# A change to a kernel

A Trainium2 kernel in raw Bass. Each change is traced through the code before it is run; then its result is given, and at the end why.

## The inputs

From the reference program:

~~~python
D_MODEL = 1024
BATCH = 1
SEQ = 512
DEPTH = 1
MEM_LEN = 256
EPS = 1e-6
HY_WIDTH = 768
HY_ORDER = 2
HY_SHORT = 3
HY_EMB = 33
HY_BANDS = (HY_EMB - 1) // 2
HY_FFN = 64
HY_FAST_PCT = 0.3
HY_SLOW_PCT = 1.5
HY_TARGET = 1e-2
FILTER_SCALE = 0.03
HEAD_DIM = 64
HEADS_PER_GROUP = 4
DIL_PAIRS = ((128, 1), (512, 4), (2048, 16))
N_GROUPS = len(DIL_PAIRS)
ATTN_HEADS = N_GROUPS * HEADS_PER_GROUP
ATTN_WIDTH = ATTN_HEADS * HEAD_DIM
ATTN_OUT = HEADS_PER_GROUP * HEAD_DIM
ROPE_THETA = 10000.0
IN_COLS = 3 * HY_WIDTH + 3 * ATTN_WIDTH
X_HEADS = 4
X_HEAD_DIM = 128
N_EXPERTS = 16
EC_FACTOR = 2
EXPERT_FF = 2048
kernel_name = "hybrid_hyena_dilated_attn_ec_moe_encoder"
_drawn_inputs = setup_inputs
def setup_inputs(seed: int = 0) -> dict:
    key = jax.random.key(seed)
    ks = jax.random.split(key, 36)
    f32 = jnp.float32
    D, W, F, E = D_MODEL, HY_WIDTH, EXPERT_FF, N_EXPERTS
    def nrm(k, shape, scale):
        return jax.random.normal(k, shape, f32) * scale
    return {
        "x": nrm(ks[0], (BATCH, SEQ, D), 1.0),
        "mem": nrm(ks[1], (BATCH, MEM_LEN, D), 1.0),
        "ln_mix_g": 1.0 + nrm(ks[2], (D,), 0.01),
        "w_in": nrm(ks[3], (D, IN_COLS), D ** -0.5),
        "hy_conv_w": nrm(ks[4], (HY_SHORT, 3 * W), HY_SHORT ** -0.5),
        "hy_conv_b": nrm(ks[5], (3 * W,), 0.02),
        "filt_w1": nrm(ks[6], (HY_EMB, HY_FFN), HY_EMB ** -0.5),
        "filt_b1": nrm(ks[7], (HY_FFN,), 0.02),
        "filt_freq1": 1.0 + nrm(ks[8], (HY_FFN,), 0.01),
        "filt_w2": nrm(ks[9], (HY_FFN, HY_FFN), HY_FFN ** -0.5),
        "filt_b2": nrm(ks[10], (HY_FFN,), 0.02),
        "filt_freq2": 1.0 + nrm(ks[11], (HY_FFN,), 0.01),
        "filt_w3": nrm(ks[12], (HY_FFN, 2 * HY_ORDER * W), FILTER_SCALE * HY_FFN ** -0.5),
        "hy_skip": nrm(ks[13], (HY_ORDER, W), 1.0),
        "w_up_hy": nrm(ks[14], (W, D), W ** -0.5),
        "w_up_attn": nrm(ks[15], (ATTN_OUT, D), ATTN_OUT ** -0.5),
        "w_gate": nrm(ks[16], (D, 2 * D), D ** -0.5),
        "b_gate": nrm(ks[17], (2 * D,), 0.01),
        "w_out": nrm(ks[18], (D, D), D ** -0.5),
        "ln_x_g": 1.0 + nrm(ks[19], (D,), 0.01),
        "ln_mem_g": 1.0 + nrm(ks[20], (D,), 0.01),
        "w_q_x": nrm(ks[21], (D, X_HEADS * X_HEAD_DIM), D ** -0.5),
        "w_kv_mem": nrm(ks[22], (D, 2 * X_HEADS * X_HEAD_DIM), D ** -0.5),
        "w_o_x": nrm(ks[23], (X_HEADS * X_HEAD_DIM, D), (X_HEADS * X_HEAD_DIM) ** -0.5),
        "ln_moe_g": 1.0 + nrm(ks[24], (D,), 0.01),
        "w_router": nrm(ks[25], (D, E), D ** -0.5),
        "w_e_gate": nrm(ks[26], (E, D, F), D ** -0.5),
        "w_e_up": nrm(ks[27], (E, D, F), D ** -0.5),
        "w_e_down": nrm(ks[28], (E, F, D), F ** -0.5),
        "ln_f_g": 1.0 + nrm(ks[29], (D,), 0.01),
    }
def setup_inputs(seed=0):
    import zlib
    import numpy as np
    out = dict(_drawn_inputs(seed))
    spreads = {}
    factors = {'ln_mix_g': 4.685,
     'filt_b1': 8.0,
     'filt_freq1': 8.0,
     'filt_b2': 8.0,
     'filt_freq2': 8.0,
     'b_gate': 8.0,
     'ln_x_g': 33.165,
     'ln_mem_g': 40.266,
     'ln_moe_g': 37.68,
     'ln_f_g': 34.326,
     'hy_conv_b': 4.111}
    for name, (base, spread) in spreads.items():
        noise = np.random.default_rng([zlib.crc32(name.encode()), seed]).standard_normal(out[name].shape)
        drawn = base * np.exp(spread * noise) if base else spread * noise
        out[name] = __import__('jax').numpy.asarray(drawn.astype(out[name].dtype))
    for name, factor in factors.items():
        out[name] = (out[name] * factor).astype(out[name].dtype)
    return out
~~~

## The kernel

This version passes the check below. Parts that the changes do not touch are left out, as marked.

~~~python
from contextlib import ExitStack
import concourse.bass as bass
from concourse import mybir
F32 = mybir.dt.float32
U32 = mybir.dt.uint32
ALU = mybir.AluOpType
ACT = mybir.ActivationFunctionType
AX = mybir.AxisListType
P = 128
SEQ = 512
NT = SEQ // P
D = 1024
KD = D // P
MEM = 256
MT = MEM // P
EPS = 1e-6
HW = 768
HC = HW // P
HYT = 3 * HC
FFN = 64
EMB = 33
SLOTS_PER_HEAD = 4
GROUPS = 3
# ... lines 24 to 26 left out
NE = 16
CAP = 2 * SEQ // NE
# ... lines 29 to 34 stand in the diff
TWO_PI = 6.283185307179586
# ... lines 36 to 38 left out
V_MIX, V_X, V_MEM, V_MOE, V_BG, V_CB, V_SKIP = 0, 8, 16, 24, 32, 48, 66
# ... lines 40 to 42 left out
def encoder_block(nc, x, mem, ln_mix_g, w_in, hy_conv_w, hy_conv_b, filt_w1, filt_b1, filt_freq1,
# ... lines 44 to 49 left out
    with ctx:
        def sb(name, shape, dt=F32):
            return ctx.enter_context(nc.sbuf_tensor(name, shape, dt))
        def sem(name):
            return ctx.enter_context(nc.semaphore(name))
        ring = sb("ring", [P, RING, 2048])
        xs = sb("xs", [P, NT, D])
        hT = sb("hT", [P, KD, SEQ])
        UT = sb("UT", [P, 9216])
        W = sb("W", [P, 16896])
        attnT = sb("attnT", [P, 2, SEQ])
        ident = sb("ident", [P, P])
        vrow = W[:, 16384:16640].rearrange("p (a d) -> p a d", a=2)
# ... lines 63 to 69 stand in the diff
        fw2 = UT[0:FFN, 576:640]
        farg = UT[0:FFN, 1024:1536]
        fk = UT[0:FFN, 1536:2048]
# ... lines 73 to 79 stand in the diff
        PTb = W[:, 13824:15360].rearrange("p (b k) -> p b k", b=2)
# ... lines 81 to 91 left out
        Kb = [[W[:, 4352 + 2048 * b + 512 * i:4864 + 2048 * b + 512 * i].rearrange("p (j c) -> p j c", j=2)
               for i in range(4)] for b in range(2)]
        Zb = [W[:, 8448 + 512 * i:8960 + 512 * i].rearrange("p (j c) -> p j c", j=2) for i in range(4)]
# ... lines 95 to 110 stand in the diff
        mhn = W[:, 11264:13312].rearrange("p (a d) -> p a d", a=MT)
        kxT = W[:, 13312:14336].rearrange("p (h t) -> p h t", h=XH)
        vx = W[:, 14336:15360].rearrange("p (b c) -> p b c", b=MT)
# ... lines 114 to 117 left out
        wua = UT[:, 3072:5120].rearrange("p (k c) -> p k c", k=2)
        hT_out = lambda a: hT[:, :, :].rearrange("p k t -> p (k t)")[:, a * D:(a + 1) * D]
# ... lines 120 to 128 left out
        gf = W[:, 11520:12544]
# ... lines 130 to 140 left out
        tval = W[:, 14688:14692]
# ... lines 142 to 151 stand in the diff
        chain = sem("dve_chain")
        pchain = sem("pool_chain")
        norms = {}
        for tag in ("mix", "mem", "xa", "moe", "fin"):
            norms[tag] = {n: sem(f"{tag}_{n}") for n in ("sq", "var", "sqrt", "scaled", "turned", "evA", "evV")}
        qkv_full, v_copied, roped, qk_turned, qk_copied = (sem(n) for n in (
            "qkv_full", "v_copied", "roped", "qk_turned", "qk_copied"))
# ... lines 159 to 161 left out
        hy_full, hy_centre, hy_conv = sem("hy_full"), sem("hy_centre"), sem("hy_conv")
        f_full, f_copied, f_sumdif, k_full, k_even, k_ready = (sem(n) for n in (
# ... lines 164 to 170 stand in the diff
            "sx_full", "sx_negmax", "sx_exp", "sx_norm", "px_turned", "px_copied", "ox_full", "ox_copied",
            "xo_full", "xo_added"))
        r_full, r_negmax, r_exp, r_aff, r_turned, r_affT, top_done, sel_turned, sel_cols, sel_bcast, pg_ready = (sem(n) for n in (
            "r_full", "r_negmax", "r_exp", "r_aff", "r_turned", "r_affT", "top_done", "sel_turned", "sel_cols",
            "sel_bcast", "pg_ready"))
        xe_full, xe_ready, ab_full, silu_done, hh_ready, hh_turned, hhT_ready, y_step, ye_ready, pt_ready, sc_full, sc_added = (sem(n) for n in (
            "xe_full", "xe_ready", "ab_full", "silu_done", "hh_ready", "hh_turned", "hhT_ready", "y_step",
            "ye_ready", "pt_ready", "sc_full", "sc_added"))
        out_written = sem("out_written")
        def cols(w, c0, k=KD, n=CW):
            return (lambda s: ring[:, s, 0:k * n].rearrange("p (k c) -> p k c", k=k),
                    w.rearrange("(k p) c -> p k c", p=P)[:, :, c0:c0 + n])
        chunks = []
        QKV0 = 3 * HW
        for g in range(GROUPS):
            for part in range(3):
                n = len(chunks)
                chunks.append(cols(w_in, QKV0 + part * AW + g * CW) + (qkv_full, 4 * (n + 1)))
# ... lines 189 to 198 stand in the diff
        KV_C = len(chunks)
        for j in range(4):
            chunks.append(cols(w_kv_mem, j * CW) + (kv_full, 2 * (j + 1)))
        QX_C = len(chunks)
        for j in range(2):
            chunks.append(cols(w_q_x, j * CW) + (qx_full, 2 * (j + 1)))
        XO_C = len(chunks)
        for j in range(2):
# ... lines 207 to 226 stand in the diff
                if part < 2:
                    w = (w_e_gate, w_e_up)[part]
                    src = w[e].rearrange("(k p) f -> p k f", p=P)[:, :, j * CW:(j + 1) * CW]
                    dst = dst.rearrange("p (k c) -> p k c", k=KD)
                else:
                    src = w_e_down[e, j * CW:(j + 1) * CW, :].rearrange("(k p) d -> p k d", p=P)
                    dst = dst.rearrange("p (k c) -> p k c", k=2)
                sp.dma_start(dst, src).then_inc(slot_loaded[slot(MOE_C + i)], 16)
            def freed_in_expert(i, base):
                j, part = i // 3, i % 3
                if part < 2:
# ... lines 238 to 246 stand in the diff
            with sp.Fori(1, NE) as e:
                for i in range(STEP):
                    if i < RING:
# ... lines 250 to 253 left out
            for a in range(NT):
                sp.wait_ge(norms["fin"]["scaled"], a + 1)
                sp.dma_start(out[0].rearrange("(m a) d -> m a d", a=NT)[:, a, :], hT_out(a)).then_inc(out_written, 16)
# ... lines 257 to 262 stand in the diff
            pool.dma_start(vrow[24:32, 0, :], ln_moe_g.rearrange("(k p) -> k p", p=P)).then_inc(ld_vec, 16)
            pool.dma_start(vrow[32:48, 0, :], b_gate.rearrange("(k p) -> k p", p=P)).then_inc(ld_vec, 16)
            pool.dma_start(vrow[48:66, 0, :], hy_conv_b.rearrange("(k p) -> k p", p=P)).then_inc(ld_vec, 16)
            pool.dma_start(vrow[66:78, 0, :], hy_skip.rearrange("o (k p) -> (o k) p", p=P)).then_inc(ld_vec, 16)
            pool.dma_start(vrow[0:54, 1, :], hy_conv_w.rearrange("s (k p) -> (s k) p", p=P)).then_inc(ld_vec, 16)
            pool.dma_start(wr[:, :, :], w_router.rearrange("(k p) e -> p k e", p=P)).then_inc(ld_wr, 16)
            pool.dma_start(rcos, c_rcos).then_inc(ld_rope, 16)
            pool.dma_start(rsin, c_rsin).then_inc(ld_rope, 16)
            pool.dma_start(masks, c_mask).then_inc(ld_mask, 16)
# ... lines 272 to 283 stand in the diff
                pool.wait_ge(ld_dec, 16 * (u + 1))
                pool.wait_ge(f_copied, 4 * (u + 1))
                if u >= 1:
                    pool.wait_ge(k_full, 4 * u)
# ... lines 288 to 299 left out
            pool.wait_ge(y_full, 2 * HC)
            pool.dma_start(mems, mem[0].rearrange("(m b) d -> m b d", b=MT)).then_inc(ld_mem, 16)
            pool.wait_ge(ox_full, XH)
            pool.wait_ge(xo_full, 8)
# ... lines 304 to 332 stand in the diff
            pe.wait_ge(s["scaled"], n)
            for k in range(KD):
                if k >= 4:
                    pe.wait_ge(s["evA" if k % 2 == 0 else "evV"], k // 2 - 1)
                for a in range(n):
                    mm = pe.transpose(ps[:, bank0 + k % 4, a * P:(a + 1) * P], src[:, a, k * P:(k + 1) * P], ident[:, :])
                mm.then_inc(s["turned"], 1)
        def norm_evac(eng, tag, dst, n, bank0, col, par):
            s = norms[tag]
            for k in range(par, KD, 2):
                eng.wait_ge(s["turned"], k + 1)
                src = ps[:, bank0 + k % 4, 0:n * P]
                if par == 0:
                    nc.scalar.activation(dst[:, k, :], src, ACT.Copy, scale=vcol[:, col + k:col + k + 1]).then_inc(s["evA"], 1)
                else:
                    nc.vector.tensor_scalar(dst[:, k, :], src, vcol[:, col + k:col + k + 1], None,
# ... lines 349 to 366 stand in the diff
                g, part = c // 3, c % 3
                for a in range(NT):
                    n = 4 * c + a
                    if part == 2:
                        act.wait_ge(qkv_full, n + 1)
                        nc.scalar.copy(vnat[:, a, g * CW:(g + 1) * CW], ps[:, n % 4, 0:CW]).then_inc(v_copied, 1)
# ... lines 373 to 381 stand in the diff
                                     scale=vcol[:, V_CW + HYT + m:V_CW + HYT + m + 1]).then_inc(hy_centre, 1)
            for p in range(16):
                act.wait_ge(s_negmax, p + 1)
                nc.scalar.activation(Sb[:, p % 2, :], Sb[:, p % 2, :], ACT.Exp, bias=st[:, 34 + p % 2:35 + p % 2],
                                     accum_out=st[:, 36 + p % 2:37 + p % 2]).then_inc(s_exp, 1)
# ... lines 387 to 396 left out
            def filter_copies(u):
                for d, dst in ((0, ff), (1, fb)):
                    for j in range(2):
                        i = 4 * u + 2 * d + j
                        act.wait_ge(f_full, i + 1)
                        if u >= 1 and d == 0 and j == 0:
                            act.wait_ge(k_full, 4 * u)
                        if u >= 1 and d == 1 and j == 0:
                            act.wait_ge(f_sumdif, u)
                        nc.scalar.copy(dst[:, 2 * j:2 * j + 2, :], ps[:, 4 + i % 4, :].rearrange(
                            "p (a c) -> p a c", a=2)).then_inc(f_copied, 1)
            def even_copies(full, base, bank0, bufs, done):
                for i in range(4):
                    act.wait_ge(full, base + i + 1)
                    nc.scalar.copy(bufs[i % 2][:, i // 2, :], ps[:, bank0 + i, 0:CH]).then_inc(done, 1)
# ... lines 412 to 443 stand in the diff
                    nc.scalar.copy(kxT[:, i, :], ps[:, 4 + i % 4, 0:MEM]).then_inc(kv_copied, 1)
                else:
                    j, b = (i - 4) // 2, i % 2
                    nc.scalar.copy(vx[:, b, j * CW:(j + 1) * CW], ps[:, 4 + i % 4, 0:CW]).then_inc(kv_copied, 1)
# ... lines 448 to 451 left out
            for h in range(XH):
                for a in range(NT):
# ... lines 454 to 457 left out
                    nc.scalar.activation(Px[:, h % 2, a, :], ps[:, 2 * (h % 2) + a // 2, (a % 2) * MEM:(a % 2 + 1) * MEM],
                                         ACT.Exp, bias=st[:, c:c + 1], scale=float(P) ** -0.5,
                                         accum_out=st[:, c + 8:c + 9]).then_inc(sx_exp, 1)
                act.wait_ge(px_turned, 2 * h + 2)
                if h >= 2:
                    act.wait_ge(ox_full, h - 1)
# ... lines 464 to 471 stand in the diff
                nc.scalar.activation(lg[:, a, :], ps[:, 4 + a, 0:NE], ACT.Exp, bias=st[:, 40 + a:41 + a],
                                     accum_out=st[:, 44 + a:45 + a]).then_inc(r_exp, 1)
            with act.Fori(0, NE) as e:
# ... lines 475 to 482 stand in the diff
                last = len(pairs) - 1
                for i, (l, r) in enumerate(pairs):
                    mm = pe.matmul(out_, l, r, start=i == 0, stop=i == last)
                return mm
# ... lines 487 to 492 left out
            norm_tensor(pe, "mix", hn, NT, 0)
# ... lines 494 to 507 left out
            for c in range(9):
                g, part = c // 3, c % 3
                arrived(pe, c)
                for a in range(NT):
# ... lines 512 to 525 left out
                    elif a == 0:
                        turn_heads(done)
# ... lines 528 to 544 stand in the diff
                if m % 2 == 0:
                    arrived(pe, HY_C + m // 2)
                if m >= 2:
                    pe.wait_ge(hy_conv, m - 1)
                c0 = (m % 2) * P
# ... lines 550 to 583 left out
            turn_attn(3)
# ... lines 585 to 590 stand in the diff
                        if u >= 1:
                            pe.wait_ge(k_ready, 4 * u)
                        elif i == 0:
                            pe.wait_ge(at_copied, NT)
                            pe.wait_ge(p_copied, 16)
                            pe.wait_ge(o_scaled, 16)
                        for s in range(2):
                            a = 2 * j + s
                            mm = pe.matmul(ps[:, 4 + i % 4, s * CH:(s + 1) * CH], h2T[:, a * P:(a + 1) * P], w3u[:, d, :],
                                           start=True, stop=True)
                        mm.then_inc(f_full, 1)
# ... lines 602 to 617 left out
            def filter_spectrum(u):
# ... lines 619 to 622 left out
                spectrum(u, 4, fs, ff, k_full, True)
# ... lines 624 to 644 stand in the diff
                    cs = slice(s * P, (s + 1) * P)
                    for par, (U_, V_) in enumerate(((Ue, Ve), (Uo, Vo))):
                        o_ = ps[:, s, :].rearrange("p (i q t) -> p i q t", i=2, q=2)[:, :, par, :]
                        pairs = []
                        for j in range(2):
                            for src, mat in ((U_, idftc), (V_, idfts)):
                                pairs.append((src[:, j, cs], mat[:, j, :].rearrange(
                                    "p (i q t) -> p i q t", i=2, q=2)[:, :, par, :]))
# ... lines 653 to 689 stand in the diff
                    i = 4 * j + a
                    if i >= 4:
                        pe.wait_ge(out_added, i - 3)
# ... lines 693 to 711 left out
            norm_tensor(pe, "xa", hn, NT, 0)
# ... lines 713 to 756 left out
            norm_tensor(pe, "moe", hn, NT, 0)
# ... lines 758 to 772 left out
            def gather(n):
                pe.wait_ge(pg_ready, n)
                for k in range(KD):
                    for a in range(NT):
                        mm = pe.matmul(ps[:, k // 4, (k % 4) * P:(k % 4 + 1) * P], hn[:, a, k * P:(k + 1) * P],
                                       Pg[:, a, :], start=a == 0, stop=a == NT - 1)
                mm.then_inc(xe_full, 1)
            def expert_pair(q, last):
                def gate_up(x, j):
# ... lines 782 to 788 stand in the diff
                                           wview(MOE_C + i + half)[:, k, :], start=k == 0, stop=k == KD - 1)
                    mm.then_inc(ab_full, 1)
                def down(x, j):
                    e = 2 * q + x
                    pe.wait_ge(hh_ready, e * FB + (j + 1))
                    for i in range(2):
                        mm = pe.matmul(ps[:, 2, (j % 2) * P + i * CAP:(j % 2) * P + (i + 1) * CAP], hh[:, j % 2, i * P:(i + 1) * P],
# ... lines 796 to 802 stand in the diff
                    w = wview(n, 2, D)
                    for i in range(2):
                        for row in range(2):
                            half = row ^ x
                            mm = pe.matmul(ps[CAP * row:CAP * row + CAP, 3, :], hhT[:, j % 2, i, :],
# ... lines 808 to 835 left out
        def _(dve):
            n = [0]
            def link(ins):
                n[0] += 1
                ins.then_inc(chain, 1)
                dve.wait_ge(chain, n[0])
# ... lines 842 to 853 left out
            nc.vector.tensor_copy(vcol[:, 0:V_ROWS], ps[:, 6, 0:V_ROWS]).then_inc(vec_ready, 1)
            nc.vector.tensor_copy(vcol[:, V_CW:V_COLS], ps[:, 7, 0:54]).then_inc(vec_ready, 1)
# ... lines 856 to 863 stand in the diff
            for g in range(GROUPS):
                for part in range(2):
# ... lines 866 to 932 left out
            def butterflies(base, full, even, bank0, B, done):
                for i in range(4):
# ... lines 935 to 941 left out
                    else:
                        link(nc.vector.tensor_tensor(B[3][:, j, :], odd, e_, ALU.subtract))
                        nc.vector.tensor_tensor(B[1][:, j, :], e_, odd, ALU.add).then_inc(done, 1)
            def products(u):
                Zp, Z1, Zq, Z2 = ZP
# ... lines 947 to 953 stand in the diff
                TT(t2, Zq, K2, ALU.mult)
                link(TT(t3, Z1, Kp, ALU.mult))
                link(TT(t1, t1, t3, ALU.add))
# ... lines 957 to 986 left out
            for u in range(2 * NU):
                butterflies(4 * u, z_full, z_even, 0, ZP, z_ready)
                products(u)
# ... lines 990 to 1001 stand in the diff
            for i in range(16):
                j, a = i // 4, i % 4
                dve.wait_ge(out_full, i + 1)
                dst = xs[:, a, j * CW:(j + 1) * CW]
# ... lines 1006 to 1012 stand in the diff
                    c = 40 + (h % 2) * 4 + a
# ... lines 1014 to 1024 left out
            for i in range(8):
                j, a = i // 4, i % 4
                dve.wait_ge(xo_full, i + 1)
# ... lines 1028 to 1034 stand in the diff
                link(nc.vector.tensor_reduce(st[:, 56 + a:57 + a], ps[:, 4 + a, 0:NE], AX.X, ALU.max))
                nc.vector.tensor_scalar(st[:, 40 + a:41 + a], st[:, 56 + a:57 + a], -1.0, None, ALU.mult).then_inc(r_negmax, 1)
# ... lines 1037 to 1098 left out
            with dve.Fori(0, NE // 2 - 1) as q:
# ... lines 1100 to 1109 stand in the diff
        "w_out", "ln_x_g", "ln_mem_g", "w_q_x", "w_kv_mem", "w_o_x", "ln_moe_g", "w_router", "w_e_gate",
# ... lines 1111 to 1157 left out
def kernel(**inputs):
# ... lines 1159 to 1169 left out
    for name, a in arrays.items():
        args.append(nc.dram_tensor(name, a.shape, _mybir.dt.from_np(a.dtype), kind="ExternalInput").ap())
    args.append(nc.dram_tensor("out_0_dram", (1, SEQ, D), F32, kind="ExternalOutput").ap())
# ... lines 1173 to 1175 left out
~~~

## The check

Each version is built for the chip and then run in the instruction-level simulator with its race detector on. The run must end, and the outputs must be finite and agree with the reference within bounds. A version can fail by a data race, a semaphore race, a deadlock, NaN or inf, wrong values, a read of memory that it has not written, or a refusal by the build. The simulator fills memory that was never written with NaN and refuses most reads of bytes that still belong to an earlier tile. The race detector takes semaphore waits and drains, with what follows from them, as order. Queue order serves between TensorE's matmuls and transposes, except in the row-tile case below; on another engine it does not order a compute instruction's write after an earlier compute instruction's read, whatever the distance. It also counts as data races, when nothing orders them, two engines on one PSUM bank and 32-partition quadrant, reads included; two matmuls from different row tiles of one tiling mode into one bank and quadrant; and two Pool instructions in which different Q7 cores both read or both write the same 16 partitions, the cores being counted from each operand's start partition. A wait on an engine's compute instruction covers its earlier compute instructions. Most reads of SBUF or PSUM bytes last written under another tensor's name are refused, padding included.

## Change 1, to the kernel above

~~~diff
--- before.py
+++ after.py
@@ -29,6 +29,7 @@
 FF = 2048
 CW = 256
 RING = 8
+RING0 = 3
 CH = 256
 NU = HW // CH
 FB = FF // CW
@@ -63,7 +64,7 @@
         vcol = sb("vcol", [P, V_COLS])
         st = sb("st", [P, 64])
         fcol = sb("fcol", [FFN, 4])
-        h2T = sb("h2T", [FFN, SEQ])
+        h2T = sb("h2T", [P, SEQ])
         uT = UT[:, :].rearrange("p (m t) -> p m t", t=SEQ)
         embT = UT[0:EMB, 0:512]
         fw1 = UT[0:EMB, 512:576]
@@ -73,7 +74,8 @@
         h1T = UT[0:FFN, 2048:2560]
         hn = W[:, 0:4096].rearrange("p (a d) -> p a d", a=NT)
         vnat = W[:, 0:3072].rearrange("p (a c) -> p a c", a=NT)
-        qT = W[:, 3072:6144].rearrange("p (g r t) -> p g r t", g=GROUPS, r=2)
+        spare = ring[:, RING0:RING, :].rearrange("p s c -> p (s c)")
+        qz = spare[:, 0:6144].rearrange("p (g h t) -> p g h t", g=GROUPS, h=SLOTS_PER_HEAD)
         kT = W[:, 6144:9216].rearrange("p (g r t) -> p g r t", g=GROUPS, r=2)
         masks = W[:, 9216:12288].rearrange("p (a k) -> p a k", a=NT)
         Sb = W[:, 12288:13824].rearrange("p (b k) -> p b k", b=2)
@@ -95,16 +97,16 @@
         ff = W[:, 10496:11520].rearrange("p (a c) -> p a c", a=NT)
         fb = W[:, 11520:12544].rearrange("p (a c) -> p a c", a=NT)
         fs = W[:, 12544:13568].rearrange("p (a c) -> p a c", a=NT)
-        znat = W[:, 13568:14592].rearrange("p (a c) -> p a c", a=NT)
+        gates = spare[:, 0:8192].rearrange("p (i t) -> p i t", i=2 * KD)
+        znat = spare[:, 8192:9216].rearrange("p (a c) -> p a c", a=NT)
         t1 = W[:, 13568:14080].rearrange("p (j c) -> p j c", j=2)
         t2 = W[:, 14080:14592].rearrange("p (j c) -> p j c", j=2)
         t3 = W[:, 14592:15104].rearrange("p (j c) -> p j c", j=2)
         dec = W[:, 15104:16128].rearrange("p (a c) -> p a c", a=NT)
-        w3u = W[0:FFN, 16128:16640].rearrange("p (d c) -> p d c", d=2)
+        w3u = W[:, 16128:16640].rearrange("p (d c) -> p d c", d=2)
         ZP = Zb
         EV = lambda B: (B[2], B[1])
         mixT = W[:, 0:4096].rearrange("p (m t) -> p m t", m=KD)
-        gs = W[:, 4096:6144].rearrange("p (b s t) -> p b s t", b=2, s=2)
         mt = W[:, 6144:7168].rearrange("p (s t) -> p s t", s=2)
         mems = W[:, 7168:9216].rearrange("p (a d) -> p a d", a=MT)
         mnT = W[:, 9216:11264].rearrange("p (k t) -> p k t", k=KD)
@@ -142,10 +144,12 @@
         ps = ctx.enter_context(nc.psum_tensor("ps", [P, 8, 512], F32))
         def psc(b0, b1, n):
             return ps[:, b0:b1, :].rearrange("p b c -> p (b c)")[:, 0:n]
-        ld_ident, ld_x, ld_vec, ld_filt, ld_rope, ld_mask = (sem(n) for n in (
-            "ld_ident", "ld_x", "ld_vec", "ld_filt", "ld_rope", "ld_mask"))
+        ld_ident, ld_vec, ld_filt, ld_rope, ld_mask = (sem(n) for n in (
+            "ld_ident", "ld_vec", "ld_filt", "ld_rope", "ld_mask"))
         ld_dft, ld_dec, ld_w3, ld_mem, ld_wr, ld_moe, ld_gf, ld_wua = (sem(n) for n in (
             "ld_dft", "ld_dec", "ld_w3", "ld_mem", "ld_wr", "ld_moe", "ld_gf", "ld_wua"))
+        ld_x = [sem(f"ld_x{a}") for a in range(NT)]
+        spare_zero, gate_full, gate_done = sem("spare_zero"), sem("gate_full"), sem("gate_done")
         slot_loaded = [sem(f"slot{i}_loaded") for i in range(RING)]
         vec_turned, vec_ready = sem("vec_turned"), sem("vec_ready")
         mlp_mm, mlp_arg, mlp_sin = sem("mlp_mm"), sem("mlp_arg"), sem("mlp_sin")
@@ -164,7 +168,7 @@
             "f_full", "f_copied", "f_sumdif", "k_full", "k_even", "k_ready"))
         z_turned, z_copied, z_full, z_even, z_ready, prod, y_full, z_new = (sem(n) for n in (
             "z_turned", "z_copied", "z_full", "z_even", "z_ready", "prod", "y_full", "z_new"))
-        mix_full, mix_gate, mix_done = sem("mix_full"), sem("mix_gate"), sem("mix_done")
+        mix_full, mix_done = sem("mix_full"), sem("mix_done")
         out_full, out_added = sem("out_full"), sem("out_added")
         kv_full, kv_copied, qx_full, qx_copied = (sem(n) for n in ("kv_full", "kv_copied", "qx_full", "qx_copied"))
         sx_full, sx_negmax, sx_exp, sx_norm, px_turned, px_copied, ox_full, ox_copied, xo_full, xo_added = (sem(n) for n in (
@@ -189,10 +193,12 @@
         HY_C = len(chunks)
         for j in range(HYT // 2):
             chunks.append(cols(w_in, j * CW) + (hy_full, 2 * (j + 1)))
+        GATE_C = len(chunks)
+        for j in range(KD):
+            chunks.append(cols(w_gate, j * CW) + (gate_full, 2 * (j + 1)))
         MIX_C = len(chunks)
         for j in range(4):
-            for w, c0, k in ((w_gate, j * CW, KD), (w_gate, D + j * CW, KD), (w_up_hy, j * CW, HC)):
-                chunks.append(cols(w, c0, k) + (mix_full, 2 * (j + 1)))
+            chunks.append(cols(w_up_hy, j * CW, HC) + (mix_full, 2 * (j + 1)))
         OUT_C = len(chunks)
         for j in range(4):
             chunks.append(cols(w_out, j * CW) + (out_full, 4 * (j + 1)))
@@ -207,20 +213,29 @@
             chunks.append(cols(w_o_x, j * 512, 4, 512) + (xo_full, 4 * (j + 1)))
         MOE_C = len(chunks)
         STEP = 3 * FB
+        assert MOE_C % RING0 == 0
         assert STEP % RING == 0
+        slots, loads, before = [], [], []
+        for n in range(MOE_C + 2 * RING):
+            k = n % RING0 if n < MOE_C else (n - MOE_C + RING0) % RING
+            earlier = [i for i in range(n) if slots[i] == k]
+            slots.append(k)
+            loads.append(len(earlier) + 1)
+            before.append(earlier[-1] if earlier else None)
         def slot(n):
-            return n % RING
+            return slots[n] if n < MOE_C else (n - MOE_C + RING0) % RING
+        def load_count(n):
+            if n < MOE_C + RING:
+                return loads[n]
+            return loads[MOE_C + (n - MOE_C) % RING] + (n - MOE_C) // RING
         def arrived(eng, n):
-            eng.wait_ge(slot_loaded[slot(n)], 16 * (n // RING + 1))
+            eng.wait_ge(slot_loaded[slot(n)], 16 * load_count(n))
         def wview(n, k=KD, c=CW):
             return ring[:, slot(n), 0:k * c].rearrange("p (k c) -> p k c", k=k)
         block = ctx.enter_context(nc.Block())
         @block.sync
         def _(sp):
-            for n, (dst, src, _, _) in enumerate(chunks):
-                if n >= RING:
-                    sp.wait_ge(chunks[n - RING][2], chunks[n - RING][3])
-                sp.dma_start(dst(slot(n)), src).then_inc(slot_loaded[slot(n)], 16)
+            sp.wait_ge(ld_x[NT - 1], 16)
             def expert_chunk(e, i):
                 j, part = i // 3, i % 3
                 dst = ring[:, slot(MOE_C + i), :]
@@ -238,9 +253,19 @@
                     sp.wait_ge(ab_full, base + j + 1)
                 else:
                     sp.wait_ge(y_step, base + j + 1)
-            for i in range(STEP):
+            for n, (dst, src, _, _) in enumerate(chunks):
+                if n >= RING0:
+                    sp.wait_ge(chunks[n - RING0][2], chunks[n - RING0][3])
+                sp.dma_start(dst(slot(n)), src).then_inc(slot_loaded[slot(n)], 16)
+                if n == OUT_C + RING0:
+                    sp.wait_ge(mix_done, KD)
+                    for i in range(RING - RING0):
+                        expert_chunk(0, i)
+            for i in range(RING - RING0, STEP):
                 if i < RING:
-                    sp.wait_ge(chunks[MOE_C - RING + i][2], chunks[MOE_C - RING + i][3])
+                    c = MOE_C - RING + i
+                    assert slot(c) == slot(MOE_C + i) and c + RING0 >= MOE_C
+                    sp.wait_ge(chunks[c][2], chunks[c][3])
                 else:
                     freed_in_expert(i - RING, 0)
                 expert_chunk(0, i)
@@ -257,6 +282,10 @@
             sp.wait_ge(out_written, 16 * NT)
         @block.gpsimd
         def _(pool):
+            nc.gpsimd.memset(spare[:, 0:6144], 0.0).then_inc(spare_zero, 1)
+            pool.wait_ge(spare_zero, 1)
+            nc.gpsimd.memset(h2T[FFN:P, :], 0.0).then_inc(spare_zero, 1)
+            pool.wait_ge(spare_zero, 2)
             pool.dma_start(vrow[0:8, 0, :], ln_mix_g.rearrange("(k p) -> k p", p=P)).then_inc(ld_vec, 16)
             pool.dma_start(vrow[8:16, 0, :], ln_x_g.rearrange("(k p) -> k p", p=P)).then_inc(ld_vec, 16)
             pool.dma_start(vrow[16:24, 0, :], ln_mem_g.rearrange("(k p) -> k p", p=P)).then_inc(ld_vec, 16)
@@ -272,12 +301,14 @@
             pool.wait_ge(at_copied, NT)
             for dst, src in ((dftc, c_dftc), (dfts, c_dfts), (dftsk, c_dftsk), (idftc, c_idftc), (idfts, c_idfts)):
                 pool.dma_start(dst, src).then_inc(ld_dft, 16)
+            nc.gpsimd.memset(w3u[FFN:P, :, :], 0.0).then_inc(spare_zero, 1)
+            pool.wait_ge(spare_zero, 3)
             w3v = filt_w3.rearrange("k (o d c) -> k o d c", o=2, d=2)
             for u in range(2 * NU):
                 o, th = u // NU, u % NU
                 if u >= 1:
                     pool.wait_ge(f_full, 4 * u)
-                pool.dma_start(w3u, w3v[:, o, :, th * CH:(th + 1) * CH]).then_inc(ld_w3, 16)
+                pool.dma_start(w3u[0:FFN, :, :], w3v[:, o, :, th * CH:(th + 1) * CH]).then_inc(ld_w3, 16)
                 if u >= 1:
                     pool.wait_ge(pchain, 4 * u)
                 pool.dma_start(dec, c_decay[:, :, th * CH:(th + 1) * CH]).then_inc(ld_dec, 16)
@@ -304,29 +335,41 @@
             pool.dma_start(iota, c_iota).then_inc(ld_moe, 16)
             pool.dma_start(tval, c_tval).then_inc(ld_moe, 16)
             pool.dma_start(gf, ln_f_g.partition_broadcast(P)).then_inc(ld_gf, 16)
+        def gate_tiles(u):
+            per = [3, 3, 3, 3, 2, 2]
+            return sum(per[:u]), sum(per[:u + 1])
         junk = UT[:, 5120:6144]
-        def norm_scalar(act, tag, src, n):
+        def norm_scalar(act, tag, src, n, pieces, ready):
             s = norms[tag]
-            for a in range(n):
-                if a >= 1:
-                    act.wait_ge(s["sq"], a)
-                nc.scalar.activation(junk, src[:, a, :], ACT.Square, accum_out=st[:, a:a + 1]).then_inc(s["sq"], 1)
+            w = D // pieces
+            for i in range(n * pieces):
+                j, a = i // n, i % n
+                ready(a, j)
+                if i >= 1:
+                    act.wait_ge(s["sq"], i)
+                c = a * pieces + j
+                nc.scalar.activation(junk[:, 0:w], src[:, a, j * w:(j + 1) * w], ACT.Square,
+                                     accum_out=st[:, c:c + 1]).then_inc(s["sq"], 1)
             act.wait_ge(s["var"], 1)
-            nc.scalar.activation(st[:, 12:12 + n], st[:, 8:8 + n], ACT.Sqrt).then_inc(s["sqrt"], 1)
-        def norm_vector(dve, link, tag, src, dst, n):
+            nc.scalar.activation(st[:, 20:20 + n], st[:, 16:16 + n], ACT.Sqrt).then_inc(s["sqrt"], 1)
+        def norm_vector(dve, link, tag, src, dst, n, pieces):
             s = norms[tag]
-            dve.wait_ge(s["sq"], n)
-            nc.vector.tensor_scalar(st[:, 8:8 + n], st[:, 0:n], 1.0 / D, EPS, ALU.mult, ALU.add).then_inc(s["var"], 1)
+            dve.wait_ge(s["sq"], n * pieces)
+            r, v, t = st[:, 24:24 + n], st[:, 16:16 + n], st[:, 28:28 + n]
+            if pieces > 1:
+                link(nc.vector.tensor_reduce(t, st[:, 0:n * pieces].rearrange("p (a j) -> p a j", a=n), AX.X, ALU.add))
+                nc.vector.tensor_scalar(v, t, 1.0 / D, EPS, ALU.mult, ALU.add).then_inc(s["var"], 1)
+            else:
+                nc.vector.tensor_scalar(v, st[:, 0:n], 1.0 / D, EPS, ALU.mult, ALU.add).then_inc(s["var"], 1)
             dve.wait_ge(s["sqrt"], 1)
-            r, v, t = st[:, 16:16 + n], st[:, 8:8 + n], st[:, 20:20 + n]
-            link(nc.vector.reciprocal(r, st[:, 12:12 + n]))
+            link(nc.vector.reciprocal(r, st[:, 20:20 + n]))
             link(nc.vector.tensor_tensor(t, r, r, ALU.mult))
             link(nc.vector.tensor_tensor(t, t, v, ALU.mult))
             link(nc.vector.tensor_scalar(t, t, -0.5, 1.5, ALU.mult, ALU.add))
             link(nc.vector.tensor_tensor(r, r, t, ALU.mult))
             if dst is not None:
                 for a in range(n):
-                    nc.vector.tensor_scalar(dst[:, a, :], src[:, a, :], st[:, 16 + a:17 + a], None,
+                    nc.vector.tensor_scalar(dst[:, a, :], src[:, a, :], st[:, 24 + a:25 + a], None,
                                             ALU.mult).then_inc(s["scaled"], 1)
         def norm_tensor(pe, tag, src, n, bank0):
             s = norms[tag]
@@ -349,18 +392,18 @@
                                             ALU.mult).then_inc(s["evV"], 1)
         @block.scalar
         def _(act):
-            act.dma_start(xs[:, :, :], x[0].rearrange("(m a) d -> m a d", a=NT)).then_inc(ld_x, 16)
+            for a in range(NT):
+                act.dma_start(xs[:, a, :], x[0].rearrange("(m a) d -> m a d", a=NT)[:, a, :]).then_inc(ld_x[a], 16)
             act.dma_start(ident[:, :], c_ident).then_inc(ld_ident, 16)
             act.dma_start(embT, c_embT).then_inc(ld_filt, 16)
             act.dma_start(fw1, filt_w1).then_inc(ld_filt, 16)
             act.dma_start(fw2, filt_w2).then_inc(ld_filt, 16)
             for i, v in enumerate((filt_b1, filt_freq1, filt_b2, filt_freq2)):
                 act.dma_start(fcol[:, i:i + 1], v.rearrange("(p o) -> p o", o=1)).then_inc(ld_filt, 16)
-            act.wait_ge(ld_x, 16)
-            norm_scalar(act, "mix", xs, NT)
+            norm_scalar(act, "mix", xs, NT, 1, lambda a, j: act.wait_ge(ld_x[a], 16))
             act.wait_ge(vec_ready, 2)
             norm_evac(act, "mix", hT, NT, 0, V_MIX, 0)
-            for i, dst in enumerate((h1T, h2T[:, :])):
+            for i, dst in enumerate((h1T, h2T[0:FFN, :])):
                 act.wait_ge(mlp_arg, i + 1)
                 nc.scalar.activation(dst, farg, ACT.Sin).then_inc(mlp_sin, 1)
             for c in range(9):
@@ -373,9 +416,13 @@
                     else:
                         m = 8 * g + 4 * part + a
                         act.wait_ge(qk_turned, m + 1)
-                        dst = (qT, kT)[part]
-                        nc.scalar.copy(dst[:, g, :, a * P:(a + 1) * P],
-                                       ps[:, 4 + m % 4, 0:2 * P].rearrange("p (r t) -> p r t", r=2)).then_inc(qk_copied, 1)
+                        src = ps[:, 4 + m % 4, 0:2 * P].rearrange("p (r t) -> p r t", r=2)
+                        if part == 0:
+                            act.wait_ge(spare_zero, 1)
+                            nc.scalar.copy(qz[0:64, g, 0:4:2, a * P:(a + 1) * P], src[0:64])
+                            nc.scalar.copy(qz[64:P, g, 1:4:2, a * P:(a + 1) * P], src[64:P]).then_inc(qk_copied, 1)
+                        else:
+                            nc.scalar.copy(kT[:, g, :, a * P:(a + 1) * P], src).then_inc(qk_copied, 1)
             def centre(m):
                 act.wait_ge(hy_full, m + 1)
                 nc.scalar.activation(uT[:, m, :], ps[:, m % 2, :], ACT.Identity, bias=vcol[:, V_CB + m:V_CB + m + 1],
@@ -412,32 +459,33 @@
             def z_copies(u):
                 o, th = u // NU, u % NU
                 if u >= 1:
-                    act.wait_ge(y_full, 2 * u)
+                    act.wait_ge(z_full, 4 * u)
                 for a in range(NT):
                     act.wait_ge(z_turned, 4 * u + a + 1)
                     nc.scalar.copy(znat[:, a, :], ps[:, a, 0:CH]).then_inc(z_copied, 1)
             filter_copies(0)
-            even_copies(k_full, 0, 4, [*EV(Kb[0])], k_even)
+            z_copies(0)
+            even_copies(k_full, 0, 4, EV(Kb[0]), k_even)
+            filter_copies(1)
             for u in range(2 * NU):
-                z_copies(u)
+                if u >= 1:
+                    act.wait_ge(prod, u)
                 even_copies(z_full, 4 * u, 0, EV(Zb), z_even)
                 if u + 1 < 2 * NU:
-                    filter_copies(u + 1)
                     if u >= 1:
                         act.wait_ge(y_full, 2 * u)
-                    even_copies(k_full, 4 * (u + 1), 4, [*EV(Kb[(u + 1) % 2])], k_even)
-            act.wait_ge(ld_mem, 16)
-            norm_scalar(act, "mem", mems, MT)
-            for m in range(KD):
-                for s in range(2):
-                    act.wait_ge(mix_full, m + 1)
-                    if m >= 2:
-                        act.wait_ge(mix_done, m - 1)
-                    nc.scalar.activation(gs[:, m % 2, s, :], ps[:, 4 * (m % 2) + s, :], ACT.Sigmoid,
-                                         bias=vcol[:, V_BG + 8 * s + m:V_BG + 8 * s + m + 1]).then_inc(mix_gate, 1)
+                    even_copies(k_full, 4 * (u + 1), 4, EV(Kb[(u + 1) % 2]), k_even)
+                for i in range(*gate_tiles(u)):
+                    act.wait_ge(gate_full, i + 1)
+                    nc.scalar.activation(gates[:, i, :], ps[:, 2 + i % 2, :], ACT.Sigmoid,
+                                         bias=vcol[:, V_BG + i:V_BG + i + 1]).then_inc(gate_done, 1)
+                if u + 1 < 2 * NU:
+                    z_copies(u + 1)
+                if u + 2 < 2 * NU:
+                    filter_copies(u + 2)
+            norm_scalar(act, "mem", mems, MT, 1, lambda a, j: act.wait_ge(ld_mem, 16))
             norm_evac(act, "mem", mnT, MT, 0, V_MEM, 0)
-            act.wait_ge(out_added, 16)
-            norm_scalar(act, "xa", xs, NT)
+            norm_scalar(act, "xa", xs, NT, 4, lambda a, j: act.wait_ge(out_added, 4 * j + a + 1))
             for i in range(8):
                 act.wait_ge(kv_full, i + 1)
                 if i < 4:
@@ -464,8 +512,7 @@
                 nc.scalar.copy(PTx[:, h % 2, :, :], ps[:, 4:6, :]).then_inc(px_copied, 1)
                 act.wait_ge(ox_full, h + 1)
                 nc.scalar.copy(oxT[:, h, :], ps[:, 6, :]).then_inc(ox_copied, 1)
-            act.wait_ge(xo_added, 8)
-            norm_scalar(act, "moe", xs, NT)
+            norm_scalar(act, "moe", xs, NT, 2, lambda a, j: act.wait_ge(xo_added, 4 * j + a + 1))
             norm_evac(act, "moe", hT, NT, 0, V_MOE, 0)
             for a in range(NT):
                 act.wait_ge(r_negmax, a + 1)
@@ -475,8 +522,8 @@
                 for j in range(FB):
                     act.wait_ge(ab_full, e * FB + (j + 1))
                     nc.scalar.activation(sil[:, j % 2, :], ps[0:CAP, j % 2, 0:CW], ACT.Silu).then_inc(silu_done, 1)
-            act.wait_ge(sc_added, NE * 4)
-            norm_scalar(act, "fin", xs, NT)
+            last = NE * 4 - 8
+            norm_scalar(act, "fin", xs, NT, 1, lambda a, j: act.wait_ge(sc_added, last + 2 * a + 2))
         @block.tensor
         def _(pe):
             def product(out_, pairs):
@@ -528,17 +575,16 @@
                         done += 1
             def scores(p):
                 a, h = p // 4, p % 4
-                r, q0 = h // 2, 64 * (h % 2)
+                r = h // 2
                 if p == 0:
                     pe.wait_ge(qk_copied, 24)
                     pe.wait_ge(v_copied, 12)
                     pe.wait_ge(roped, 24)
                 else:
                     pe.wait_ge(s_masked, p)
-                q = lambda g: qT[q0:q0 + 64, g, r, a * P:(a + 1) * P]
-                pe.matmul(ps[:, 2, :], q(0), kT[q0:q0 + 64, 0, r, :], start=True, stop=True)
+                pe.matmul(ps[:, 2, :], qz[:, 0, h, a * P:(a + 1) * P], kT[:, 0, r, :], start=True, stop=True)
                 for g in (1, 2):
-                    mm = pe.matmul(ps[:, 3, (g - 1) * P:g * P], q(g), kT[q0:q0 + 64, g, r, a * P:(a + 1) * P],
+                    mm = pe.matmul(ps[:, 3, (g - 1) * P:g * P], qz[:, g, h, a * P:(a + 1) * P], kT[:, g, r, a * P:(a + 1) * P],
                                    start=True, stop=True)
                 mm.then_inc(s_full, 1)
             def hyena_tile(m):
@@ -585,6 +631,8 @@
             hyena_tile(17)
             def filter_time(u):
                 pe.wait_ge(ld_w3, 16 * (u + 1))
+                if u == 0:
+                    pe.wait_ge(spare_zero, 3)
                 for d in range(2):
                     for j in range(2):
                         i = 4 * u + 2 * d + j
@@ -624,21 +672,33 @@
             def turn_z(u):
                 th = u % NU
                 if u < NU:
-                    pe.wait_ge(hy_conv, 18 if u == 0 else 18)
+                    pe.wait_ge(hy_conv, HYT)
                 else:
                     pe.wait_ge(z_new, 2 * (u - NU + 1))
+                if u >= 1:
+                    pe.wait_ge(z_ready, 4 * u)
+                    pe.wait_ge(gate_done, gate_tiles(u)[0])
                 for a in range(NT):
-                    if u >= 1 and a == 0:
-                        pe.wait_ge(z_new, 2 * u)
                     for s in range(2):
                         mm = pe.transpose(ps[:, a, s * P:(s + 1) * P], uT[:, 2 * th + s, a * P:(a + 1) * P], ident[:, :])
                     mm.then_inc(z_turned, 1)
+            def gate_tile(i):
+                if i % 2 == 0:
+                    arrived(pe, GATE_C + i // 2)
+                if i >= 2:
+                    pe.wait_ge(gate_done, i - 1)
+                c0 = (i % 2) * P
+                product(ps[:, 2 + i % 2, :], [(wview(GATE_C + i // 2)[:, k, c0:c0 + P], hT[:, k, :]) for k in range(KD)]
+                        ).then_inc(gate_full, 1)
             def z_spectrum(u):
                 pe.wait_ge(z_copied, 4 * (u + 1))
+                if u >= 1:
+                    pe.wait_ge(z_new, 2 * u)
                 spectrum(u, 0, znat, znat, z_full, False)
             def inverse(u):
                 pe.wait_ge(prod, u + 1)
-                pe.wait_ge(z_ready, 4 * (u + 1))
+                if u + 1 < 2 * NU:
+                    pe.wait_ge(z_copied, 4 * (u + 2))
                 Ue, Uo = Kb[u % 2][0], Kb[u % 2][2]
                 Ve, Vo = t3, t1
                 for s in range(2):
@@ -653,37 +713,39 @@
                         mm = product(o_, pairs)
                     mm.then_inc(y_full, 1)
             filter_time(0)
+            turn_z(0)
             filter_spectrum(0)
+            filter_time(1)
             for u in range(2 * NU):
-                turn_z(u)
                 z_spectrum(u)
                 if u + 1 < 2 * NU:
-                    filter_time(u + 1)
                     filter_spectrum(u + 1)
+                pe.wait_ge(z_ready, 4 * (u + 1))
+                for i in range(*gate_tiles(u)):
+                    gate_tile(i)
+                if u + 1 < 2 * NU:
+                    turn_z(u + 1)
                 inverse(u)
+                if u + 2 < 2 * NU:
+                    filter_time(u + 2)
             pe.wait_ge(z_new, 4 * NU)
             pe.wait_ge(k_ready, 8 * NU)
             pe.wait_ge(z_ready, 8 * NU)
+            pe.wait_ge(gate_done, 2 * KD)
             for m in range(KD):
                 j, c0 = m // 2, (m % 2) * P
-                c = MIX_C + 3 * j
                 if m == 0:
                     pe.wait_ge(ld_wua, 16)
                 if m % 2 == 0:
-                    for i in range(3):
-                        arrived(pe, c + i)
+                    arrived(pe, MIX_C + j)
                 if m >= 2:
                     pe.wait_ge(mix_done, m - 1)
-                b = 4 * (m % 2)
-                cs = slice(c0, c0 + P)
-                product(ps[:, b, :], [(wview(c)[:, k, cs], hT[:, k, :]) for k in range(KD)])
-                product(ps[:, b + 1, :], [(wview(c + 1)[:, k, cs], hT[:, k, :]) for k in range(KD)])
-                product(ps[:, b + 2, :], [(wview(c + 2, HC)[:, k, cs], uT[:, k, :]) for k in range(HC)])
-                product(ps[:, b + 3, :], [(wua[:, k, m * P:(m + 1) * P], attnT[:, k, :]) for k in range(2)]
+                b = 4 + 2 * (m % 2)
+                product(ps[:, b, :], [(wview(MIX_C + j, HC)[:, k, c0:c0 + P], uT[:, k, :]) for k in range(HC)])
+                product(ps[:, b + 1, :], [(wua[:, k, m * P:(m + 1) * P], attnT[:, k, :]) for k in range(2)]
                         ).then_inc(mix_full, 1)
+            norm_tensor(pe, "mem", mhn, MT, 0)
             pe.wait_ge(mix_done, KD)
-            pe.wait_ge(mix_gate, 2 * KD)
-            norm_tensor(pe, "mem", mhn, MT, 0)
             for j in range(4):
                 arrived(pe, OUT_C + j)
                 for a in range(NT):
@@ -782,7 +844,7 @@
                     e, i = 2 * q + x, 3 * j
                     for c in (i, i + 1):
                         n = MOE_C + c
-                        pe.wait_ge(slot_loaded[slot(n)], e * (16 * STEP // RING) + 16 * (n // RING + 1))
+                        pe.wait_ge(slot_loaded[slot(n)], e * (16 * STEP // RING) + 16 * load_count(n))
                     for k in range(KD):
                         for half in range(2):
                             mm = pe.matmul(ps[CAP * half:CAP * half + CAP, j % 2, 0:CW], xeT[:, k, x * CAP:(x + 1) * CAP],
@@ -796,7 +858,7 @@
                                        ident[0:CAP, 0:CAP], start=True, stop=True)
                     mm.then_inc(hh_turned, 1)
                     n = MOE_C + 3 * j + 2
-                    pe.wait_ge(slot_loaded[slot(n)], e * (16 * STEP // RING) + 16 * (n // RING + 1))
+                    pe.wait_ge(slot_loaded[slot(n)], e * (16 * STEP // RING) + 16 * load_count(n))
                     pe.wait_ge(hhT_ready, e * FB + (j + 1))
                     if j == 0 and x == 1:
                         pe.wait_ge(ye_ready, 4 * q + 2)
@@ -856,8 +918,7 @@
             dve.wait_ge(vec_ready, 2)
             dve.wait_ge(ld_filt, 16 * 7)
             reduce_angle(0)
-            dve.wait_ge(ld_x, 16)
-            norm_vector(dve, link, "mix", xs, hn, NT)
+            norm_vector(dve, link, "mix", xs, hn, NT, 1)
             norm_evac(dve, "mix", hT, NT, 0, V_MIX, 1)
             reduce_angle(1)
             dve.wait_ge(ld_rope, 32)
@@ -947,7 +1008,6 @@
                 Kp, K1, Kq, K2 = Kb[u % 2]
                 dve.wait_ge(z_ready, 4 * (u + 1))
                 dve.wait_ge(k_ready, 4 * (u + 1))
-                dve.wait_ge(z_full, 4 * (u + 1))
                 if u >= 1:
                     dve.wait_ge(y_full, 2 * u)
                 TT(t1, Zp, K1, ALU.mult)
@@ -990,12 +1050,14 @@
                 if u + 1 < 2 * NU:
                     butterflies(4 * (u + 1), k_full, k_even, 4, Kb[(u + 1) % 2], k_ready)
                 gate(u)
-            norm_vector(dve, link, "mem", mems, mhn, MT)
+            norm_vector(dve, link, "mem", mems, mhn, MT, 1)
             for m in range(KD):
-                b = 4 * (m % 2)
-                dve.wait_ge(mix_gate, 2 * m + 2)
-                nc.vector.tensor_tensor(mt[:, 0, :], gs[:, m % 2, 0, :], ps[:, b + 2, :], ALU.mult)
-                link(nc.vector.tensor_tensor(mt[:, 1, :], gs[:, m % 2, 1, :], ps[:, b + 3, :], ALU.mult))
+                b = 4 + 2 * (m % 2)
+                dve.wait_ge(mix_full, m + 1)
+                if m == 0:
+                    dve.wait_ge(gate_done, 2 * KD)
+                nc.vector.tensor_tensor(mt[:, 0, :], gates[:, m, :], ps[:, b, :], ALU.mult)
+                link(nc.vector.tensor_tensor(mt[:, 1, :], gates[:, KD + m, :], ps[:, b + 1, :], ALU.mult))
                 nc.vector.tensor_tensor(mixT[:, m, :], mt[:, 0, :], mt[:, 1, :], ALU.add).then_inc(mix_done, 1)
                 dve.wait_ge(mix_done, m + 1)
             norm_evac(dve, "mem", mnT, MT, 0, V_MEM, 1)
@@ -1006,7 +1068,7 @@
                 nc.vector.tensor_tensor(dst, dst, ps[:, 4 + a, 0:CW], ALU.add).then_inc(out_added, 1)
             dve.wait_ge(out_added, 16)
             dve.wait_ge(out_full, 16)
-            norm_vector(dve, link, "xa", xs, hn, NT)
+            norm_vector(dve, link, "xa", xs, hn, NT, 4)
             norm_evac(dve, "xa", hT, NT, 0, V_X, 1)
             for h in range(XH):
                 for a in range(NT):
@@ -1028,7 +1090,7 @@
                 dst = xs[:, a, j * 512:(j + 1) * 512]
                 nc.vector.tensor_tensor(dst, dst, ps[:, a, :], ALU.add).then_inc(xo_added, 1)
             dve.wait_ge(xo_added, 8)
-            norm_vector(dve, link, "moe", xs, hn, NT)
+            norm_vector(dve, link, "moe", xs, hn, NT, 2)
             norm_evac(dve, "moe", hT, NT, 0, V_MOE, 1)
             for a in range(NT):
                 dve.wait_ge(r_full, a + 1)
@@ -1100,10 +1162,10 @@
                 expert_pair(q, False)
             expert_pair(NE // 2 - 1, True)
             dve.wait_ge(sc_added, NE * 4)
-            norm_vector(dve, link, "fin", xs, None, NT)
+            norm_vector(dve, link, "fin", xs, None, NT, 1)
             dve.wait_ge(ld_gf, 16)
             for a in range(NT):
-                nc.vector.scalar_tensor_tensor(out=hT_out(a), in0=xs[:, a, :], scalar=st[:, 16 + a:17 + a], in1=gf,
+                nc.vector.scalar_tensor_tensor(out=hT_out(a), in0=xs[:, a, :], scalar=st[:, 24 + a:25 + a], in1=gf,
                                                op0=ALU.mult, op1=ALU.mult).then_inc(norms["fin"]["scaled"], 1)
 _INS = ["x", "mem", "ln_mix_g", "w_in", "hy_conv_w", "hy_conv_b", "filt_w1", "filt_b1", "filt_freq1",
         "filt_w2", "filt_b2", "filt_freq2", "filt_w3", "hy_skip", "w_up_hy", "w_up_attn", "w_gate", "b_gate",
~~~

### Trace

**1. Hunks in order.**
- `RING0 = 3`. `h2T` and `w3u` grow to 128 partitions.
- `qT` becomes `qz` = `spare[:, 0:6144]`, where `spare` is ring slots 3..7.
- `gates` = `spare[0:8192]`, `znat` = `spare[8192:9216]`. `gs` is removed.
- Semaphores: `ld_x[a]`, `spare_zero`, `gate_full`, `gate_done` are new, `mix_gate` is gone.
- Chunks: 8 gate chunks, 4 mix chunks, new `slot` and `load_count`. SP prefetches 5 expert chunks early.
- Pool: three memsets.
- Norms are split into pieces and the `st` columns move.
- ACT, PE and DVE: the Hyena loop is reordered, gate tiles use banks 2/3, mix uses banks 4..7, waits move.

**2. Ring counts.** HY_C=9, GATE_C=18, MIX_C=26, OUT_C=30, KV_C=34, QX_C=38, XO_C=40, MOE_C=42, and 42 % 3 = 0. Slots 0..2 take 14 loads each.
- Expert chunks 0..4 go to slots 3..7 with count 1. Chunks 5..7 go to slots 0..2 with count 15.
- For i=5, c=39 and slot(39)=0=slot(47), 42>=42, so the assert holds. i=7 gives c=41, slot 2.
- Each expert adds 24/8=3 loads per slot, matching `e * 48`.

**3. Early expert prefetch over `gates` and `znat`.** It is issued at n=33 after `mix_done >= 8`. DVE's last read of `gates` precedes that increment. PE's last `znat` read precedes `mix_full`, which DVE waited on. Chunk 33 waits on chunk 30's `out_full >= 4`, which PE reaches after `mix_done`. No cycle forms.

**4. `qz`.** 3×4×512 = 6144 columns. Pool zeroes it, and ACT waits `spare_zero >= 1` before its copies. Heads 0 and 2 fill rows 0:64, heads 1 and 3 fill rows 64:128, and the zero half cancels the other head of `kT[:, g, r]`. PE waits `qk_copied >= 24`, still one increment per m. Pool waits after each memset, so the three increments of `spare_zero` are ordered.

**5. `w3u` memset against `vrow`.** `w3u[64:128]` at columns 16128:16640 overlaps `vrow` rows 64:78 at 16384:16640. The memset follows `pool.wait_ge(at_copied, NT)`, the wait that already guarded the `w3u` load over rows 0:64 of `vrow`. PE read `vrow` before the attention transposes that `at_copied` follows. PE waits `spare_zero >= 3` before `filter_time(0)`. Both padded operands are zero in rows 64:128.

**6. `st` columns.** Pieces use 0:16, v 16:20, sqrt 20:24, r 24:28, t 28:32. The printed other users lie at 34 and above. For "xa", c = 4a+j <= 15, and the reduce views `(a j)` the same way. The final scale reads 24+a. The "fin" waits `sc_added >= 58, 60, 62, 64` assume a-major order in the last pair, and those lines are left out.

**7. PE order.** ft0, tz0, fs0, ft1. Then for each u: zs(u), fs(u+1), gates(u), tz(u+1), inv(u), ft(u+2).
- `turn_z(3)` needs `z_new >= 2` from gate(0), long done.
- `turn_z(5)` needs `z_new >= 6` from gate(2), and inv(2) is earlier. No cycle forms.
- DVE order is bf_z(u), products(u), bf_k(u+1), gate(u). products(u) waits `y_full >= 2u`, met by inv(u-1).
- ACT `wait prod >= u` is met before inv(u-1).

**8. Banks 0..3.**
- Gate tiles write 2/3 after `z_ready >= 4(u+1)`. The DVE butterflies take `even` as an argument and consume ACT's even copies, so both readers are done. The wait lines themselves are left out.
- tz(1) waits `z_ready >= 4` and `gate_done >= gate_tiles(1)[0] = 3`, covering tiles 0..2. tz(5) waits for 14, and 14 tiles are issued.
- inv(u) writes banks 0/1 after `z_copied >= 4(u+2)`. For u=5 the wait `z_ready >= 24` precedes the gate tiles.
- zs(u) waits `z_copied` and `z_new >= 2u`, so gate(u-1) has finished reading banks 0/1.

**9. Does tz(u+1) overwrite banks 0/1 while gate(u-1) reads them?** zs(u) waited `z_new >= 2u` earlier on PE, which closes it. ACT's z_copies(u+1) reads banks 0..3 before inv(u) writes, so it never meets gate(u).

**10. Does tz(0) collide with Hyena readers?** It waits `hy_conv >= 18`. ft0, just before it, waits `at_copied`, `p_copied` and `o_scaled`. These also order the score reads of `qz` before the sigmoid writes into `gates`, through `gate_full`.

**11. `znat` and `Zb`.** z_copies(u) waits `z_full >= 4u`, so zs(u-1) has read `znat`. ACT's even copies into `Zb` wait `prod >= u`. DVE's own `Zb` writes follow products(u-1) through the `z_even` and `z_full` chain.

**12. `t1`, `t2`, `t3`.** These no longer alias `znat`, so dropping `z_full` from products is safe. The rewrite after inv(u-1) is closed by `y_full >= 2u`.

**13. Banks 4..7 and filter buffers.**
- ft(u+2) waits `k_ready >= 4(u+2)`, given by bf_k(u+1), which follows products(u). inv(u) already needed products(u).
- ft1 waits `k_ready >= 4`, from the initial bf_k(0).
- filter_copies(1) waits `k_full >= 4` and `f_sumdif >= 1`.
- On ACT, fc(u+2) comes before even_z(u+1), and on PE ft(u+2) comes before zs(u+1), so the orders agree.
- Pool loads `w3u` for unit u after `f_full >= 4u`.
- ACT writes `Kb[(u+1)%2]` after `y_full >= 2u`. DVE's bf_k(u+1) follows products(u), which waited for the same value.

**14. Gate chunks.** Chunk 18 waits on chunk 15 (`hy_full >= 14`), and chunk 21 on `gate_full >= 2`. Tile 2 needs chunk 19 and tile 6 needs chunk 21. Mix chunk 28 waits `gate_full >= 16`, and chunk 29 waits `mix_full >= 2`. Tile i reads columns 128i of `w_gate` with bias `V_BG + i`, so `gates[m]` and `gates[8+m]` match the old pair.

**15. Mix and "mem" norm.** Mix writes banks 4/5 and 6/7, reused after `mix_done >= m-1`.
- `norm_tensor("mem")` writes banks 0..3 after PE's waits `gate_done >= 16` and `z_new >= 12`.
- For k=6 it waits `evA >= 2`, and for k=5 it waits `evV >= 1`. DVE gives `evV` after its mix loop, and all `mix_full` increments are issued before that, so there is no cycle.
- ACT and DVE evacuate different banks by parity.
- The out stage waits `mix_done >= 8` before writing banks 4..7.

**16. Does ACT's later "mem" norm clash?** `junk` = UT[5120:6144] lies in `uT` tiles 10 and 11. The write follows `ld_mem`, issued after `y_full >= 12`, the same wait as before the change. Whether gate(u) still reads those tiles depends on lines left out.
- `mnT` (W 9216:11264) is written after the "turned" increments, which follow the PE waits of step 15.
- The "xa" squares overwrite `st[0:16]`. The "mem" read of `st[0:2]` finished before `var`, which ACT waited on.
- Piece (a, j) of `xs` is read after `out_added >= 4j+a+1`, and DVE's later adds touch disjoint pieces.

**17. Forecast.** No printed line shows a certain fault. The riskiest new access is tz(u+1) writing banks 2/3 just after the gate tiles, closed by `pe.wait_ge(gate_done, gate_tiles(u)[0])`. Residual risk lies in the unprinted `sc_added` order and butterfly waits. A pass is expected.

Verdict before the run: it passes the check (chance of passing: 66 in 100).

### Result

The version passed the check.

## Why change 1 passed

A near version failed with a data race:

~~~text
RaceCondition: Serialization hazard (Pool instruction with Q7 core 4 writing SBUF partitions 64-79 then Pool instruction with Q7 core 0 writing SBUF partitions 64-79): the earlier instruction is Pool instruction #5 and engine Pool is only synchronized with Pool instructions through #4 when the current instruction issues; two Q7 cores both reading, or both writing, the same 16 SBUF partitions at the same time can corrupt data and hang the Pool engine (seen on trn2 hardware). Make the Pool engine wait for the earlier instruction's completion before it issues the current one.
Earlier instruction:
[cut]
~~~

From that version to this one (the hunks that bear on the fault; 5 others are left out):

~~~diff
--- before.py
+++ after.py
@@ -281,5 +284,7 @@
         def _(pool):
             nc.gpsimd.memset(spare[:, 0:6144], 0.0).then_inc(spare_zero, 1)
+            pool.wait_ge(spare_zero, 1)
             nc.gpsimd.memset(h2T[FFN:P, :], 0.0).then_inc(spare_zero, 1)
+            pool.wait_ge(spare_zero, 2)
             pool.dma_start(vrow[0:8, 0, :], ln_mix_g.rearrange("(k p) -> k p", p=P)).then_inc(ld_vec, 16)
             pool.dma_start(vrow[8:16, 0, :], ln_x_g.rearrange("(k p) -> k p", p=P)).then_inc(ld_vec, 16)
~~~

The weak point is the pair of new memsets at the head of the Pool block. `memset(spare[:, 0:6144], 0.0)` starts at partition 0, so Q7 core 4 writes partitions 64-79. `memset(h2T[FFN:P, :], 0.0)` starts at partition 64, and cores are counted from the operand's start partition, so core 0 writes those same partitions.

The deciding rule comes from the message: two Q7 cores writing the same 16 partitions at once can corrupt data and hang Pool. It concerns partitions, not bytes, so the different tensors do not separate the two writes. The Trainium skill, "GPSIMD Engine Reference", states that a core starts the next Pool instruction once its own share is done, so program order is no barrier between cores.

`pool.wait_ge(spare_zero, 1)` between the two memsets closes this. The near version issued them back to back, and its message names core 4 then core 0 on partitions 64-79. That matches this pair, likely with the `spare` memset as instruction #5; the message as printed does not name the tensors. `pool.wait_ge(spare_zero, 2)` then lets the `h2T` memset finish before later Pool work; no run shown removes it alone. The simulator pass settles nothing about the chip, where this hazard is real.

The trace in hindsight. Step 4 cited the deciding line, "Pool waits after each memset", but only as ordering the `spare_zero` increments; no step counted Q7 cores. Step 17 ranked banks 2/3 as riskiest, while the near run failed on the memsets.

Step 5, "rows 64:78 at 16384:16640": this holds for the `vrow` view, but those rows are loaded only in `vrow[..., 0, :]`, columns 16384:16512. Step 12, "These no longer alias `znat`": only `t1` and `t2` (13568:14592) did; `t3` starts at 14592.

Steps 5, 6, 8, 10 and 16 rested on left-out lines. For this simulator run, the pass settles the `sc_added` order, the butterfly waits and the `junk` overlap.

To carry over. When a change adds Pool compute instructions such as padding memsets, count the Q7 cores from each operand's start partition. Where different cores in two instructions both read or both write the same 16 partitions, even in different tensors, check that a Pool wait that covers the earlier one's completion, or an explicit drain, stands between them.
